# A change to a kernel

A Trainium2 kernel in raw Bass. Each change is traced through the code before it is run; then its result is given, and at the end why.

## The inputs

From the reference program:

~~~python
D_MODEL = 1024
BATCH = 1
SEQ = 256
DEPTH = 2
HEAD_DIM = 64
D_ATTN = D_MODEL // 2
ATTN_HEADS = D_ATTN // HEAD_DIM
Q_BLOCK = 128
D_CONV = D_MODEL // 4
CONV_K = 3
D_POOL = D_MODEL // 4
POOL_WINDOWS = (2, 4, 8, 16)
POOL_GROUPS = len(POOL_WINDOWS)
POOL_GROUP_DIM = D_POOL // POOL_GROUPS
POOL_OUT_DIM = D_MODEL // POOL_GROUPS
N_BRANCHES = 3
D_FF = -(-8 * D_MODEL // (3 * 256)) * 256
EPS = 1e-6
IN_SIZES = (D_ATTN, D_ATTN, D_ATTN, ATTN_HEADS, D_CONV, D_CONV, D_CONV, D_POOL, N_BRANCHES * D_MODEL)
D_IN = sum(IN_SIZES)
IN_SPLITS = tuple(int(v) for v in np.cumsum(IN_SIZES)[:-1])
N_MIXERS = 2
N_MLA_LAYERS = (DEPTH + 1) // 2
N_DIL_LAYERS = DEPTH // 2
MLA_HEADS = 16
MLA_NOPE = 64
MLA_ROPE = 32
MLA_QK = MLA_NOPE + MLA_ROPE
MLA_V = 64
Q_LORA = 3 * D_MODEL // 8
KV_LORA = D_MODEL // 4
MLA_IN = Q_LORA + KV_LORA + MLA_ROPE
ROPE_THETA = 10000.0
DIL_GROUPS = ((128, 1), (512, 4), (2048, 16))
N_DIL_GROUPS = len(DIL_GROUPS)
DIL_HEADS = 16
N_MOD = 6
def setup_inputs(seed=0):
    out = dict(first_inputs(seed))
    for name, value in second_inputs(seed + 1).items():
        if name != "x":
            out[name + "_2"] = value
    return out
def setup_inputs(seed=0):
    import zlib
    import numpy as np
    out = dict(_drawn_inputs(seed))
    spreads = {}
    factors = {'q_norm_g': 8.0,
     'k_norm_g': 8.0,
     'norm_ffn_g': 3.127,
     'norm_mix_2': 8.0,
     'norm_mlp_2': 2.954,
     'mla_g_qa_2': 8.0,
     'mla_w_qb_2': 3.361,
     'mla_g_kva_2': 8.0,
     'mla_g_q_2': 8.0,
     'mla_g_k_2': 8.0,
     'dil_g_q_2': 8.0,
     'dil_g_k_2': 8.0,
     'rel_bias_2': 8.0}
    for name, (base, spread) in spreads.items():
        noise = np.random.default_rng([zlib.crc32(name.encode()), seed]).standard_normal(out[name].shape)
        drawn = base * np.exp(spread * noise) if base else spread * noise
        out[name] = jnp.asarray(drawn.astype(out[name].dtype))
    for name, factor in factors.items():
        out[name] = (out[name] * factor).astype(out[name].dtype)
    return out
~~~

## The kernel

This version passes the check below. Parts that the changes do not touch are left out, as marked.

~~~python
from contextlib import ExitStack
import concourse.bass as bass
from concourse import mybir
F32 = mybir.dt.float32
F32R = mybir.dt.float32r
BF16 = mybir.dt.bfloat16
I32 = mybir.dt.int32
ALU = mybir.AluOpType
ACT = mybir.ActivationFunctionType
AX = mybir.AxisListType.X
P = 128
S = 256
TT = S // P
D = 1024
# ... lines 15 to 26 left out
DH = 16
NG = 3
# ... lines 29 to 42 left out
NU = S // 8
# ... lines 44 to 52 left out
def host_constants():
# ... lines 54 to 62 left out
    c["dilmask"] = dil.reshape(TT, P, NG * S)
# ... lines 64 to 80 left out
def block_pair(nc, ins, out):
    A = ins
    with ExitStack() as ctx:
        def sem(name):
            return ctx.enter_context(nc.semaphore(name))
        def sb(name, shape, dt=F32, at=None):
            return (at or ctx).enter_context(nc.sbuf_tensor(name, shape, dt))
        bias_dram = nc.dram_tensor("bias_scratch", (TT, DH, P, NG * S), F32, kind="Internal").ap()
# ... lines 89 to 106 left out
        gain2 = sb("gain2", [P, DEPTH, 2, DK])
        cosn, sinn = sb("cosn", [P, TT, 16]), sb("sinn", [P, TT, 16])
        poolw = sb("poolw", [P, 2, S])
        gq8 = sb("gq8", [P, 8])
        nmax, zsum, rz = (sb(n, [P, 2, TT]) for n in ("nmax", "zsum", "rz"))
        mx = sb("mx", [P, 2, TT])
        def c_mix(l): return 8 * l
        def c_ffn(l): return 16 + 8 * l
        def c_psc(l): return 32 + 8 * l
        def c_mix2(l): return 48 + 8 * l
        def c_mlp2(l): return 64 + 8 * l
        def c_conv(l, j): return 80 + 6 * l + 2 * j
        C_COND, C_QA, C_KVA = 92, 100, 103
        def b_ada(l): return 48 * l
        B_Q1, B_K1, B_DQ, B_DK, B_MQ, B_MK = 96, 98, 100, 103, 106, 107
        with ExitStack() as ph:
            rowA, rowB = sb("rowA", [NA_ROWS, P], at=ph), sb("rowB", [NB_ROWS, P], at=ph)
            pos_t = sb("pos_t", [P, TT], I32, ph)
            posf = sb("posf", [P, TT], at=ph)
            freq = sb("freq", [P, 16], at=ph)
            ang = sb("ang", [P, 6, TT * 16], at=ph)
            angi = sb("angi", [P, TT * 16], I32, ph)
        with ExitStack() as ph:
            sq1 = sb("sq1", [P, D], at=ph)
            xn1 = sb("xn1", [P, TT, D], at=ph)
        with ExitStack() as ph:
            gates = sb("gates", [P, 24, S], at=ph)
            qT1, kT1 = sb("qT1", [P, 4, S], at=ph), sb("kT1", [P, 4, S], at=ph)
            V1 = sb("V1", [P, TT, DA], at=ph)
            zf, tf = sb("zf", [H1, S], at=ph), sb("tf", [H1, S], at=ph)
            mf, ncum = sb("mf", [H1, S], at=ph), sb("ncum", [H1, S], at=ph)
            zero8 = sb("zero8", [H1, S], at=ph)
            sqh = [sb(f"sqh{i}", [P, 512], at=ph) for i in range(2)]
            qn = [sb(f"qn{i}", [P, TT, 256], at=ph) for i in range(2)]
            cxs, cbs = sb("cxs", [P, 2, S], at=ph), sb("cbs", [P, 2, S], at=ph)
            zc = sb("zc", [P, 2, S + 2], at=ph)
            cva, cvb = sb("cva", [P, 2, S], at=ph), sb("cvb", [P, 2, S], at=ph)
            pu, s2, s4 = (sb(n, [P, 2, S + PAD], at=ph) for n in ("pu", "s2", "s4"))
            s8, s16 = (sb(n, [P, S + PAD], at=ph) for n in ("s8", "s16"))
            pd = sb("pd", [P, 2, S], at=ph)
            L1, P1 = ([sb(f"{n}{i}", [P, 3 * P], at=ph) for i in range(2)] for n in ("L1_", "P1_"))
            PT1 = [sb(f"PT1_{i}", [P, 3 * P], at=ph) for i in range(2)]
            mg = gates[:, 2 * DK:3 * DK, :]
            mt = [sb(f"mt{i}", [P, 2, S], at=ph) for i in range(2)]
        with ExitStack() as ph:
            sqf = sb("sqf", [P, D], at=ph)
            xnf = sb("xnf", [P, TT, D], at=ph)
            ada_raw = [sb(f"ada_raw{i}", [P, D], at=ph) for i in range(AR)]
            ada_tmp = [sb(f"ada_tmp{i}", [P, D], at=ph) for i in range(2)]
            ada_acc = sb("ada_acc", [P, 3 * D], at=ph)
            sg = [sb(f"sg{i}", [P, 2, S], at=ph) for i in range(2)]
            dmask = sb("dmask", [P, NG, S], at=ph)
            posb = sb("posb", [96, S], I32, ph)
            hi16, lo16 = sb("hi16", [96, S], at=ph), sb("lo16", [96, S], at=ph)
            ihi, ilo = sb("ihi", [96, S], I32, ph), sb("ilo", [96, S], I32, ph)
            relk, relq = sb("relk", [96, S], at=ph), sb("relq", [96, S], at=ph)
            thr = sb("thr", [96, 1], at=ph)
            stepmat = sb("stepmat", [32, 96], at=ph)
            relb = sb("relb", [32, NG * DH], at=ph)
            dres = sb("dres", [96, 3, NG * DH], at=ph)
# ... lines 167 to 173 stand in the diff
        with ExitStack() as ph:
            lat = sb("lat", [P, TT, 672], at=ph)
            latn = sb("latn", [P, TT, 640], at=ph)
            q96 = sb("q96", [P, TT, MH * MQK], at=ph)
            rt = sb("rt", [P, 4, TT * MH * 16], at=ph)
            qTm, kTm = sb("qTm", [MQK, MH, S], at=ph), sb("kTm", [MQK, MH, S], at=ph)
            Vm = sb("Vm", [P, TT, MH * 64], at=ph)
            krope = sb("krope", [P, TT, MROPE], at=ph)
            sq96 = sb("sq96", [P, MH * MQK], at=ph)
        with ExitStack() as ph:
            Pm = [sb(f"Pm{i}", [P, TT, S], at=ph) for i in range(3)]
            PTm = [sb(f"PTm{i}", [P, TT, S], at=ph) for i in range(2)]
            gbc0 = sb("gbc0", [P, D], at=ph)
            gy0 = [sb(f"gy0_{i}", [P, TT, 256], at=ph) for i in range(2)]
        with ExitStack() as ph:
            sqd = sb("sqd", [P, D], at=ph)
            xnd = sb("xnd", [P, TT, D], at=ph)
        with ExitStack() as ph:
            qTd, kTd = ([sb(f"{n}{i}", [P, NG, 2, S], at=ph) for i in range(2)] for n in ("qTd", "kTd"))
            Vd = [sb(f"Vd{i}", [P, NG, TT, 256], at=ph) for i in range(2)]
            sqh2 = [sb(f"sqh2_{i}", [P, 512], at=ph) for i in range(2)]
            qn2 = [sb(f"qn2_{i}", [P, TT, 256], at=ph) for i in range(2)]
            biasb = [sb(f"biasb{i}", [P, TT, NG * S], at=ph) for i in range(2)]
            Ld = [sb(f"Ld{i}", [P, TT, NG * S], at=ph) for i in range(2)]
            PTd = sb("PTd", [P, NG, TT, S], at=ph)
            gbc = sb("gbc", [P, D], at=ph)
            gy1 = [sb(f"gy1_{i}", [P, TT, 256], at=ph) for i in range(2)]
        with ExitStack() as ph:
            sqp = sb("sqp", [P, D], at=ph)
            xnp = sb("xnp", [P, TT, D], at=ph)
            rl = [sb(f"rl{i}", [P, 2, S], at=ph) for i in range(2)]
            gbc2 = sb("gbc2", [P, D], at=ph)
            gy2 = sb("gy2", [P, 512], at=ph)
            ada_raw2 = [sb(f"ada_raw2_{i}", [P, D], at=ph) for i in range(AR)]
            ada_tmp2 = [sb(f"ada_tmp2_{i}", [P, D], at=ph) for i in range(2)]
            ada_acc2 = [sb(f"ada_acc2_{i}", [P, 3 * D], at=ph) for i in range(2)]
            ada_rawv = [sb(f"ada_rawv{i}", [P, D], at=ph) for i in range(AV)]
        bank = [ctx.enter_context(nc.psum_tensor(f"bank{i}", [P, 512], F32)) for i in range(WB + AB)]
        s_raw = [sem(f"raw_arrived{i}") for i in range(RAW)]
        s_hi, s_lo = sem("high_part_ready"), sem("low_part_ready")
        s_w, s_a, s_acc = sem("projection_summed"), sem("attention_summed"), sem("down_chunk_added")
        drained = [sem(f"bank_drained{i}") for i in range(WB + AB)]
        s_rows, s_const, s_set = sem("rows_loaded"), sem("constants_loaded"), sem("memsets_done")
        s_cols, s_ropein, s_rope = sem("columns_ready"), sem("angles_ready"), sem("rope_ready")
        s_x = sem("x_loaded")
        s_ss, s_ms, s_rstd, s_xn = sem("squares_summed"), sem("mean_square_ready"), sem("rstd_ready"), sem("x_normed")
        s_hhi, s_hlo = sem("h_high_ready"), sem("h_low_ready")
        s_sq = sem("head_squares_ready")
        s_z, s_zt, s_cum = sem("forget_logit_ready"), sem("forget_softplus_ready"), sem("forget_sum_ready")
        s_cv, s_cvhi, s_cvlo = sem("conv_ready"), sem("conv_high_ready"), sem("conv_low_ready")
        s_pd = sem("pool_ready")
        s_nmax, s_exp, s_rz = sem("row_max_ready"), sem("exp_ready"), sem("row_sum_inverted")
        s_athi = sem("attn_high_ready")
        s_hidhi, s_hidlo = sem("hidden_high_ready"), sem("hidden_low_ready")
# ... lines 228 to 234 stand in the diff
        s_roped, s_sum96, s_hid32 = sem("heads_rotated"), sem("head96_squares_summed"), sem("hidden_ready")
        s_adav = [sem(f"ada_arrived_vector{i}") for i in range(AV)]
        s_adastep = sem("ada_vector_step")
        s_x2, s_mg = sem("x_updated"), sem("branches_merged")
        s_dc, s_ac, s_pc = sem("vector_step"), sem("scalar_step"), sem("pool_step")
        s_out = sem("out_stored")
        chunks, chunk_at, names = [], {}, []
        def chunk(name, src):
            chunk_at[name] = len(chunks)
            names.append(name)
            chunks.append(src)
        def kmajor(w, c0, n):
            return w[:, c0:c0 + n].rearrange("(k p) n -> p k n", p=P)
        for l in range(DEPTH):
            w_in = A["w_in"][l]
            chunk(("F", l), kmajor(w_in, F_AT, P))
            for n, c0 in (("Q", 0), ("K", DA), ("V", 2 * DA)):
                for c in range(2):
                    chunk((n, l, c), kmajor(w_in, c0 + 256 * c, 256))
            for n, c0 in (("PX", PX_AT), ("CX", CX_AT), ("CC", CC_AT), ("CB", CB_AT)):
                chunk((n, l), kmajor(w_in, c0, 256))
            for c in range(12):
                chunk(("G", l, c), kmajor(w_in, G_AT + 256 * c, 256))
            chunk(("CO", l), kmajor(A["w_conv_out"][l], 0, D))
            for c in range(2):
                chunk(("AO", l, c), kmajor(A["w_attn_out"][l], 512 * c, 512))
            for c in range(4):
                chunk(("WO", l, c), kmajor(A["w_o"][l], 256 * c, 256))
            for c in range(NF1 + 1):
                if c < NF1:
                    chunk(("GT", l, c), kmajor(A["w_ffn_in"][l], 256 * c, 256))
                    chunk(("UP", l, c), kmajor(A["w_ffn_in"][l], FF1 + 256 * c, 256))
                if c:
                    chunk(("DN", l, c - 1), kmajor(A["w_ffn_out"][l][256 * (c - 1):256 * c, :], 0, D))
        for i in range(DEPTH):
            if i == 0:
                for c in range(3):
                    chunk(("LI", c), kmajor(A["mla_w_in_2"][0], 256 * c, min(256, 672 - 256 * c)))
                for c in range(4):
                    chunk(("QB", c), kmajor(A["mla_w_qb_2"][0], 384 * c, 384))
                for c in range(2):
                    chunk(("KV", c), kmajor(A["mla_w_kvb_2"][0], D * c, D))
                for c in range(4):
                    chunk(("MO", 0, c), kmajor(A["mla_w_o_2"][0], 256 * c, 256))
            else:
                for j in range(4):
                    for g in range(NG):
                        for n in range(3):
                            chunk(("D", j, g, n), kmajor(A["dil_w_in_2"][0], (3 * g + n) * D + 256 * j, 256))
                for c in range(4):
                    chunk(("MO", 1, c), kmajor(A["dil_w_o_2"][0], 256 * c, 256))
            for c in range(NF2 + 1):
                if c < NF2:
                    chunk(("M1", i, c), kmajor(A["mlp_w1_2"][i], 256 * c, 256))
                if c:
                    chunk(("M2", i, c - 1), kmajor(A["mlp_w2_2"][i][256 * (c - 1):256 * c, :], 0, D))
        def view(buf, c):
            kk, n = chunks[c].shape[1:]
            return buf[:, 0:kk * n].rearrange("p (k n) -> p k n", k=kk)
        h_done, n_pairs = {}, 0
# ... lines 295 to 315 left out
        def dilated(project, scores, exps, turn_probs, values, turn_pair, ready):
            left = [("D", j, g, m3) for j in range(DH // HB) for g in range(NG) for m3 in range(3)]
# ... lines 318 to 321 left out
            ahead(0, 3 * NG)
            for j in range(DH // HB):
# ... lines 324 to 336 left out
                ahead(j + 1, 3 * NG)
# ... lines 338 to 340 left out
        def _(pe):
# ... lines 342 to 369 left out
            def feature_major(name, w, cols, a_hi, a_lo, k0, kk):
                bk = begin("w", name)
                for t, c0 in enumerate(cols):
                    for k in range(kk):
                        m = mm3(bk[:, S * t:S * t + S], w[0][:, k, c0:c0 + P], w[1][:, k, c0:c0 + P],
                                a_hi[:, k0 + k, :], a_lo[:, k0 + k, :], k == 0, k == kk - 1)
                end(m, name)
            def token_major(name, w, c0, nc_, a_hi, a_lo, k0, kk, toks=(0, 1)):
                bk = begin("w", name)
                for i, t in enumerate(toks):
                    for k in range(kk):
                        m = mm3(bk[:, 256 * i:256 * i + nc_], a_hi[:, k0 + k, P * t:P * t + P],
                                a_lo[:, k0 + k, P * t:P * t + P], w[0][:, k, c0:c0 + nc_], w[1][:, k, c0:c0 + nc_],
# ... lines 383 to 436 left out
            for l in range(DEPTH):
# ... lines 438 to 528 left out
                norm(2 * l + 1, xnf)
# ... lines 530 to 532 left out
                end(pe.matmul(bk[0:96, 0:NG * DH], stepmat[:, :], relb[:, :], start=True, stop=True), ("steps", l))
                accs = None
                def biases(u):
                    if u >= NU:
                        return
                    pe.wait_ge(s_g, NU * l + u + 1)
                    bk = begin("w", ("B", l, u))
                    gb = Gst[(NU * l + u) % 2]
# ... lines 541 to 663 left out
            def scores(j, i):
                u = unitd(HB * j + i)
                r0, pr = 64 * (i % 2), i // 2
                for g in range(NG):
# ... lines 668 to 672 left out
            def turn_probs(j, i):
                u = unitd(HB * j + i)
                pe.wait_ge(s_exp, 2 * u + 2)
                for g in range(NG):
# ... lines 677 to 683 left out
            def values(j, i):
                u = unitd(HB * j + i)
                for g in range(NG):
                    emptied(pe, ("T", u, g))
                head_out(u, lambda kt: Vd[j % 2][:, kt // 2, kt % 2, HD * i:HD * i + HD],
                         lambda kt, t: PTd[:, kt // 2, kt % 2, P * t:P * t + P], (range(2 * NG),) * 2)
            def ready(j):
                for g in range(NG):
# ... lines 692 to 838 left out
        def _(act):
# ... lines 840 to 907 left out
            for l in range(DEPTH):
# ... lines 909 to 933 left out
                       .then_inc(drain_sem(("V", l, c)), 1)
                    if c == 0:
                        qk_out(3)
                for nm in ("PX", "CX", "CC", "CB"):
                    split_ahead((nm, l))
                    if nm == "CC":
                        continue
                    dst = {"PX": pu[:, :, PAD:], "CX": cxs[:, :, :], "CB": cbs[:, :, :]}[nm]
                    bk = full(act, (nm, l))
                    act.activation(dst, bk[:, :].rearrange("p (a s) -> p a s", a=2), ACT.Copy)\
                       .then_inc(drain_sem((nm, l)), 1)
                g = 0
                def gate(c):
                    split_ahead(("G", l, c))
                    bk = full(act, ("G", l, c))
                    act.activation(gates[:, 2 * c:2 * c + 2, :], bk[:, :].rearrange("p (a s) -> p a s", a=2), ACT.Tanh,
                                   scale=0.5).then_inc(drain_sem(("G", l, c)), 1)
                segs = ((0, P), (P, 3 * P))
                for i in range(H1 + 3):
                    if i < H1:
                        u = unit1(l, i)
                        if i >= 2:
                            full(act, ("T", u - 2))
                        exps(u, lambda t: L1[u % 2][:, segs[t][0]:segs[t][1]], lambda t: P1[u % 2][:, segs[t][0]:segs[t][1]])
                    if g < 12:
                        gate(g)
                        g += 1
                    if 1 <= i <= H1:
                        u = unit1(l, i - 1)
                        bk = full(act, ("T", u))
                        act.activation(PT1[u % 2][:, :], bk[:, 0:3 * P], ACT.Copy).then_inc(drain_sem(("T", u)), 1)
                    if g < 12 and i % 4 == 0:
                        gate(g)
                        g += 1
                    if i >= 4 and i % 2 == 0:
                        at_high(unit1(l, i - 4) // 2, (i - 4) // 2)
                while g < 12:
                    gate(g)
                    g += 1
                act.wait_ge(s_cv, l + 1)
                act.activation(aT_hi[:, 4:6, :], cvb[:, :, :], ACT.Copy).then_inc(s_cvhi, 1)
                split_ahead(("CO", l))
                split_ahead(("AO", l, 0))
                split_ahead(("AO", l, 1))
                for kp in range(4):
                    act.wait_ge(s_mg, 4 * l + kp + 1)
                    h_high(0, mg[:, 2 * kp:2 * kp + 2, :], hT_hi[:, 2 * kp:2 * kp + 2, :], 2, 0.5)
                for c in range(4):
                    split_ahead(("WO", l, c))
                norm_sums(2 * l + 1, sqf)
                norm_high(2 * l + 1)
                act.wait_ge(s_xn, 2 * (2 * l + 1) + 2)
                for dst, src in ((posb[:, :], A["positions_2"][0:1, :].broadcast_to([96, S])), (thr[:, :], A["thr"]),
                                 (stepmat[:, :], A["stepmat"]), (relb[:, :], A["rel_bias_2"]),
                                 (dmask[:, :, :], A["dilmask"][l].rearrange("p (g s) -> p g s", g=NG))):
                    act.dma_start(dst, src).then_inc(s_bin, 16)
                def store_biases(units):
                    for u in units:
                        if u >= 0 and u % 4 == 3:
                            emptied(act, ("B", l, u))
# ... lines 994 to 1000 stand in the diff
                        split_ahead(("GT", l, c))
                        bk = full(act, ("GT", l, c))
                        if c >= 2:
                            emptied(act, ("UP", l, c - 2))
                        act.activation(sg[c % 2][:, :, :], bk[:, :].rearrange("p (a s) -> p a s", a=2), ACT.Silu)\
                           .then_inc(drain_sem(("GT", l, c)), 1)
                        store_biases([3 * c - 1])
                        split_ahead(("UP", l, c))
                        store_biases([3 * c])
                        emptied(act, ("UP", l, c))
                        if c >= 3:
                            act.wait_ge(*chunk_done[chunk_at[("DN", l, c - 3)]])
                        act.activation(aT_hi[:, 2 * (c % 3):2 * (c % 3) + 2, :], h32[c % 2][:, :, :], ACT.Copy)\
# ... lines 1014 to 1020 stand in the diff
                    act.activation(dst[:, 512 * half:512 * half + 512], bk[:, :], ACT.Copy)\
                       .then_inc(drain_sem(("gb", e, half)), 1)
            def wo(i):
                for c in range(4):
                    split_ahead(("MO", i, c))
            def mlp(i):
                norm_sums(5 + 2 * i, sqp)
                norm_high(5 + 2 * i)
                gate_rows(2 * i + 1, gbc2)
                for c in range(NF2 + 1):
                    if c < NF2:
                        split_ahead(("M1", i, c))
                        bk = full(act, ("M1", i, c))
                        if c >= 2:
                            act.wait_ge(s_hid32, NF2 * i + c - 1)
                        act.activation(rl[c % 2][:, :, :], bk[:, :].rearrange("p (a s) -> p a s", a=2), ACT.Relu)\
                           .then_inc(drain_sem(("M1", i, c)), 1)
                        act.wait_ge(s_hid32, NF2 * i + c + 1)
                        if c >= 3:
                            act.wait_ge(*chunk_done[chunk_at[("M2", i, c - 3)]])
                        act.activation(aT_hi[:, 2 * (c % 3):2 * (c % 3) + 2, :], h32[c % 2][:, :, :], ACT.Copy)\
                           .then_inc(s_hidhi, 1)
                    if c:
                        split_ahead(("M2", i, c - 1))
            norm_sums(4, sqm)
            norm_high(4)
            for c in range(3):
                split_ahead(("LI", c))
                w = min(256, 672 - 256 * c)
                bk = full(act, ("LI", c))
                act.activation(lat[:, :, 256 * c:256 * c + w], bk[:, :].rearrange("p (t n) -> p t n", t=TT)[:, :, 0:w],
                               ACT.Copy).then_inc(drain_sem(("LI", c)), 1)
            emptied(act, ("LI", 0))
            emptied(act, ("LI", 1))
            for t in range(TT):
                for n, (a, b) in enumerate(((0, QL), (QL, QL + KVL))):
                    ins = act.activation(sq96[:, a:b], lat[:, t, a:b], ACT.Square,
                                         accum_out=ss[:, 0, 2 * t + n:2 * t + n + 1])
                    if (t, n) == (1, 1):
                        ins.then_inc(s_latss, 1)
                    else:
                        link(ins)
            norm_high(0, "latT", 3)
            for c in range(4):
                split_ahead(("QB", c))
                for t in range(TT):
                    bk = full(act, ("QB", c, t))
                    act.activation(q96[:, t, 384 * c:384 * c + 384], bk[:, 0:384], ACT.Copy)\
                       .then_inc(drain_sem(("QB", c, t)), 1)
            def squares96(n):
                act.wait_ge(s_roped, n + 1)
                for t in range(TT):
                    if n or t:
                        act.wait_ge(s_sum96, 2 * n + t)
                    act.activation(sq96[:, :], q96[:, t, :], ACT.Square).then_inc(s_sq96, 1)
            def turned96(what, dst, col):
                for hp in range(MH // 2):
                    bk = full(act, (what, hp))
                    act.activation(dst[:, 2 * hp:2 * hp + 2, :], bk[0:MQK, :].rearrange("p (a s) -> p a s", a=2),
                                   ACT.Copy, scale=col).then_inc(drain_sem((what, hp)), 1)
# ... lines 1081 to 1116 left out
            def bias_load(n):
                if n >= 2:
                    act.wait_ge(s_nmax, unitd(n - 2) + 1)
                act.dma_start(biasb[n % 2][:, :, :], bias_dram[:, n, :, :].rearrange("t p k -> p t k"))\
                   .then_inc(s_bld[n % 2], 16)
# ... lines 1122 to 1127 left out
                               scale=col).then_inc(drain_sem(("qkT", r)), 1)
            def project(chunk_name):
                _, j, g, m3 = chunk_name
                split_ahead(chunk_name)
                if m3 < 2:
                    r = 8 + 6 * j + 2 * g + m3
                    head_squares(chunk_name, r, sqh2[r % 2])
                else:
                    bk = full(act, chunk_name)
                    act.activation(Vd[j % 2][:, g, :, :], bk[:, :].rearrange("p (t n) -> p t n", t=TT), ACT.Copy)\
                       .then_inc(drain_sem(chunk_name), 1)
                if todo:
                    qk_out(*todo.pop(0))
                if m3 < 2:
                    todo.append((j, g, m3))
            def head_exps(j, i):
                u = unitd(HB * j + i)
                exps(u, lambda t: Ld[u % 2][:, t, :], lambda t: Ld[u % 2][:, t, :])
                if HB * j + i + 2 < DH:
                    bias_load(HB * j + i + 2)
            def turn_probs(j, i):
                u = unitd(HB * j + i)
                for g in range(NG):
                    bk = full(act, ("T", u, g))
                    act.activation(PTd[:, g, :, :], bk[:, :].rearrange("p (a s) -> p a s", a=2), ACT.Copy)\
                       .then_inc(drain_sem(("T", u, g)), 1)
            for n in range(2):
                bias_load(n)
            dilated(project, idle, head_exps, turn_probs, idle,
                    lambda j, p: at_high(unitd(HB * j + 2 * p) // 2, 2 * j + p), idle)
            gate_rows(2, gbc)
            wo(1)
            mlp(1)
        @block.vector
        def _(dve):
            steps, split_next, e = [0], [0], [0]
            def link(ins):
                steps[0] += 1
                ins.then_inc(s_dc, 1)
                dve.wait_ge(s_dc, steps[0])
            def split_ahead(name, ahead=2):
                while split_next[0] <= min(chunk_at[name] + ahead, len(chunks) - 1):
                    c = split_next[0]
                    split_next[0] += 1
                    dve.wait_ge(s_hi, c + 1)
                    dve.tensor_tensor(view(wlo[c % SPL], c), view(raw[c % RAW], c), view(whi[c % SPL], c).bitcast(F32),
                                      ALU.subtract).then_inc(s_lo, 1)
            def mean_square(src, width, n):
                i = e[0]
                e[0] += 1
                dve.tensor_scalar(ms[:, i % 2, 0:width], src, 1.0 / n, EPS, ALU.mult, ALU.add).then_inc(s_ms, 1)
                return i
            def rms(src, width, n):
                i = mean_square(src, width, n)
                dve.wait_ge(s_rstd, i + 1)
                return rstd[:, i % 2, :]
            def norm(ev, xn):
                dve.wait_ge(s_ss, 2 * ev + 2)
                r = rms(ss[:, 0, 0:TT], TT, D)
                for t in range(TT):
                    dve.tensor_scalar(xn[:, t, :], x[:, t, :], r[:, t:t + 1], None, ALU.mult).then_inc(s_xn, 1)
# ... lines 1189 to 1198 stand in the diff
            hc = [0]
            def h_low(src, dst_lo, dst_hi, scale=None):
                hc[0] += 1
                dve.wait_ge(s_hhi, hc[0])
                if scale is None:
                    dve.tensor_tensor(dst_lo, src, dst_hi.bitcast(F32), ALU.subtract).then_inc(s_hlo, 1)
                else:
                    dve.scalar_tensor_tensor(out=dst_lo, in0=src, scalar=scale, in1=dst_hi.bitcast(F32), op0=ALU.mult,
                                             op1=ALU.subtract).then_inc(s_hlo, 1)
            def norm_out(names, gain, shift, tiles):
                for kp, nm in enumerate(names):
                    bk = full(dve, nm)
                    w = min(2, tiles - 2 * kp)
                    for i in range(w):
                        k = 2 * kp + i
                        b = bk[:, S * i:S * i + S]
                        if shift is None:
                            ins = dve.tensor_scalar(h32[kp % 2][:, i, :], b, gain(k), None, ALU.mult)
                        else:
                            ins = dve.tensor_scalar(h32[kp % 2][:, i, :], b, gain(k), shift(k), ALU.mult, ALU.add)
                        if i < w - 1:
                            link(ins)
                    ins.then_inc(drain_sem(nm), 1)
                    h_low(h32[kp % 2][:, 0:w, :], hT_lo[:, 2 * kp:2 * kp + w, :], hT_hi[:, 2 * kp:2 * kp + w, :])
            unfinished = []
            def finish_head_norm():
                if not unfinished:
                    return
                i, job, r, buf = unfinished.pop(0)
                dve.wait_ge(s_rstd, i + 1)
                rr = rstd[:, i % 2, :]
                bk = full(dve, job)
                if r >= 2:
                    full(dve, ("qkT", r - 2))
                dve.tensor_tensor(buf[:, :, :].rearrange("p t (h n) -> p (t h) n", n=HD),
                                  bk[:, :].rearrange("p (a n) -> p a n", n=HD),
                                  rr[:, 0:8].unsqueeze(2).broadcast_to([P, 8, HD]), ALU.mult)\
                   .then_inc(drain_sem(job), 1)
            def begin_head_norm(job, r, sqbuf, buf):
                dve.wait_ge(s_sq, r + 1)
                dve.tensor_reduce(ss[:, 1, 0:8], sqbuf[:, :].rearrange("p (a n) -> p a n", n=HD), AX, ALU.add)\
                   .then_inc(s_hn, 1)
                dve.wait_ge(s_hn, r + 1)
                unfinished.append((mean_square(ss[:, 1, 0:8], 8, HD), job, r, buf))
            def invert_sums(u):
                dve.wait_ge(s_exp, 2 * u + 2)
                if u >= 2:
                    emptied(dve, ("O", u - 2))
                dve.reciprocal(rz[:, u % 2, :], zsum[:, u % 2, :]).then_inc(s_rz, 1)
            def scale_out(u):
                bk = full(dve, ("O", u))
                dve.wait_ge(s_rz, u + 1)
                dve.tensor_tensor(h32[u // 2 % 2][:, 0, :].rearrange("p (t n) -> p t n", t=TT)[:, :, HD * (u % 2):HD * (u % 2) + HD],
                                  bk[:, 0:TT * HD].rearrange("p (t n) -> p t n", t=TT),
                                  rz[:, u % 2, :].unsqueeze(2).broadcast_to([P, TT, HD]), ALU.mult)\
                   .then_inc(drain_sem(("O", u)), 1)
            def at_low(pair, k):
                bk = full(dve, ("OT", pair))
                dve.wait_ge(s_athi, pair + 1)
                dve.tensor_tensor(aT_lo[:, k, :], bk[:, 0:S], aT_hi[:, k, :].bitcast(F32), ALU.subtract)\
# ... lines 1259 to 1301 left out
            for l in range(DEPTH):
# ... lines 1303 to 1410 left out
                    split_ahead(nm)
                    bk = full(dve, nm)
                    xs = x[:, :, 256 * c:256 * c + 256]
                    dve.tensor_tensor(xs, xs, bk[:, :].rearrange("p (t n) -> p t n", t=TT), ALU.add).then_inc(drain_sem(nm), 1)
                norm(2 * l + 1, xnf)
                norm_out([("nrm", 2 * l + 1, kp) for kp in range(4)], lambda k: colA[:, c_ffn(l) + k:c_ffn(l) + k + 1], None, DK)
                dve.wait_ge(s_bin, BIN * (l + 1))
                link(dve.tensor_single_scalar(ihi[:, :], posb[:, :], 16, ALU.arith_shift_right))
                link(dve.tensor_single_scalar(ilo[:, :], posb[:, :], 65535, ALU.bitwise_and))
                link(dve.tensor_copy(hi16[:, :], ihi[:, :]))
                link(dve.tensor_copy(lo16[:, :], ilo[:, :]))
                link(dve.tensor_scalar(relk[:, :], hi16[:, :], hi16[:, 0:1], 65536.0, ALU.subtract, ALU.mult))
                link(dve.tensor_scalar(relq[:, :], lo16[:, :], lo16[:, 0:1], None, ALU.subtract))
                link(dve.tensor_tensor(relk[:, :], relk[:, :], relq[:, :], ALU.add))
                link(dve.tensor_scalar(relq[:, :], relk[:, :], thr[:, 0:1], None, ALU.add))
                bk = full(dve, ("steps", l))
                dve.tensor_copy(dres[:, 0, :], bk[0:96, 0:NG * DH]).then_inc(drain_sem(("steps", l)), 1)
                emptied(dve, ("steps", l))
                for n in range(3):
                    link(dve.tensor_copy(dpart[:, n, :], dres[:, n, :]))
                    if n < 2:
                        link(dve.tensor_tensor(dres[:, n + 1, :], dres[:, n, :], dpart[:, n, :], ALU.subtract))
                    link(dve.tensor_copy(dsel[32 * n:32 * n + 32, :], dpart[32 * n:32 * n + 32, n, :]))
                def steps_of(u):
                    if u >= NU:
                        return
                    if u >= 2:
                        full(dve, ("B", l, u - 2))
                    dve.tensor_tensor(Gst[(NU * l + u) % 2][:, :, :],
                                      relk[:, 8 * u:8 * u + 8].unsqueeze(2).broadcast_to([96, 8, P]),
                                      relq[:, P * l:P * l + P].unsqueeze(1).broadcast_to([96, 8, P]), ALU.is_ge)\
                       .then_inc(s_g, 1)
                steps_of(0)
                for c in range(NF1 + 1):
                    if c < NF1:
                        split_ahead(("GT", l, c))
                        steps_of(3 * c + 1)
                        if c:
                            bias_out(l, 3 * c - 1)
                        split_ahead(("UP", l, c))
                        steps_of(3 * c + 2)
                        bias_out(l, 3 * c)
                        emptied(dve, ("GT", l, c))
                        nm = ("UP", l, c)
                        bk = full(dve, nm)
                        dve.tensor_tensor(h32[c % 2][:, :, :], bk[:, :].rearrange("p (a s) -> p a s", a=2), sg[c % 2][:, :, :],
                                          ALU.mult).then_inc(drain_sem(nm), 1)
                        emptied(dve, nm)
                        dve.wait_ge(s_hidhi, NF1 * l + c + 1)
                        sl = 2 * (c % 3)
                        dve.tensor_tensor(aT_lo[:, sl:sl + 2, :], h32[c % 2][:, :, :], aT_hi[:, sl:sl + 2, :].bitcast(F32),
                                          ALU.subtract).then_inc(s_hidlo, 1)
                    if c:
                        split_ahead(("DN", l, c - 1))
                    if c < NF1:
                        steps_of(3 * c + 3)
                        bias_out(l, 3 * c + 1)
                for q in range(4):
                    nm = ("DN", l, "sum", q)
                    t, half = divmod(q, 2)
# ... lines 1471 to 1477 stand in the diff
                norm_out([("nrm", ev, kp) for kp in range(4)], lambda k: gain2[:, i, which, k:k + 1],
                         lambda k: mods[:, i, 24 * which + k:24 * which + k + 1], DK)
            def wo(i):
                emptied(dve, ("gb", 2 * i, 1))
                emptied(dve, ("gb", 2 * i, 0))
                for c in range(4):
                    nm = ("MO", i, c)
                    split_ahead(nm)
                    bk = full(dve, nm)
                    y = (gy0, gy1)[i][c % 2]
                    rows = (gbc0, gbc)[i]
                    dve.tensor_tensor(y[:, :, :], bk[:, :].rearrange("p (t n) -> p t n", t=TT),
                                      rows[:, 256 * c:256 * c + 256].unsqueeze(1).broadcast_to([P, TT, 256]), ALU.mult)\
                       .then_inc(drain_sem(nm), 1)
                    emptied(dve, nm)
                    xs = x[:, :, 256 * c:256 * c + 256]
                    link(dve.tensor_tensor(xs, xs, y[:, :, :], ALU.add))
                dve.tensor_copy(mx[:, 0, :], mx[:, 0, :]).then_inc(s_x2, 1)
            def ada_step(q):
                k, cb = divmod(q, 3)
                dve.wait_ge(s_adav[q % AV], 16 * (q // AV + 1))
                acc, w = ada_acc2[1][:, D * cb:D * cb + D], ada_rawv[q % AV][:, :]
                if q >= 3:
                    dve.wait_ge(s_adastep, q - 2)
                    ins = dve.scalar_tensor_tensor(out=acc, in0=w, scalar=csil[:, k:k + 1], in1=acc, op0=ALU.mult, op1=ALU.add)
                else:
                    ins = dve.tensor_scalar(acc, w, csil[:, k:k + 1], None, ALU.mult)
                ins.then_inc(s_adastep, 1)
            def mlp(i):
                norm2(5 + 2 * i, i, 1, xnp)
                for c in range(NF2 + 1):
                    if c < NF2:
                        nm = ("M1", i, c)
                        split_ahead(nm)
                        emptied(dve, nm)
                        dve.tensor_tensor(h32[c % 2][:, :, :], rl[c % 2][:, :, :], rl[c % 2][:, :, :], ALU.mult)\
                           .then_inc(s_hid32, 1)
                        dve.wait_ge(s_hidhi, 2 * NF1 + NF2 * i + c + 1)
                        sl = 2 * (c % 3)
                        dve.tensor_tensor(aT_lo[:, sl:sl + 2, :], h32[c % 2][:, :, :], aT_hi[:, sl:sl + 2, :].bitcast(F32),
                                          ALU.subtract).then_inc(s_hidlo, 1)
                    if c:
                        split_ahead(("M2", i, c - 1))
                    if i == 0 and c >= 2:
                        for q in range(2 * (c - 2), min(2 * (c - 2) + 2, NP_ADA)):
                            ada_step(q)
                emptied(dve, ("gb", 2 * i + 1, 1))
                for q in range(4):
                    nm = ("M2", i, "sum", q)
                    t, half = divmod(q, 2)
                    bk = full(dve, nm)
                    dve.tensor_tensor(gy2[:, :], bk[:, :], gbc2[:, 512 * half:512 * half + 512], ALU.mult)\
                       .then_inc(drain_sem(nm), 1)
                    emptied(dve, nm)
                    xs = x[:, t, 512 * half:512 * half + 512]
                    ins = dve.tensor_tensor(xs, xs, gy2[:, :], ALU.add)
                    if i == DEPTH - 1:
                        ins.then_inc(s_final, 1)
                        dve.wait_ge(s_final, q + 1)
                    else:
# ... lines 1538 to 1623 left out
            def scores(j, i):
                n = HB * j + i
                u = unitd(n)
                dve.wait_ge(s_bld[n % 2], 16 * (n // 2 + 1))
                if n >= 2:
                    full(dve, ("T", u - 2, NG - 1))
                for g in range(NG):
# ... lines 1631 to 1633 left out
                for g in range(NG):
# ... lines 1635 to 1663 left out
~~~

## The check

Each version is built for the chip and then run in the instruction-level simulator with its race detector on. The run must end, and the outputs must be finite and agree with the reference within bounds. A version can fail by a data race, a semaphore race, a deadlock, NaN or inf, wrong values, a read of memory that it has not written, or a refusal by the build. The simulator fills memory that was never written with NaN and refuses most reads of bytes that still belong to an earlier tile. The race detector takes semaphore waits and drains, with what follows from them, as order. Queue order serves between TensorE's matmuls and transposes, except in the row-tile case below; on another engine it does not order a compute instruction's write after an earlier compute instruction's read, whatever the distance. It also counts as data races, when nothing orders them, two engines on one PSUM bank and 32-partition quadrant, reads included; two matmuls from different row tiles of one tiling mode into one bank and quadrant; and two Pool instructions in which different Q7 cores both read or both write the same 16 partitions, the cores being counted from each operand's start partition. A wait on an engine's compute instruction covers its earlier compute instructions. Most reads of SBUF or PSUM bytes last written under another tensor's name are refused, padding included.

## Change 1, to the kernel above

~~~diff
--- before.py
+++ after.py
@@ -167,7 +167,9 @@
             dpart = sb("dpart", [96, 3, NG * DH], BF16, ph)
             dsel = sb("dsel", [96, NG * DH], BF16, ph)
             Gst = [sb(f"Gst{i}", [96, 8, P], BF16, ph) for i in range(2)]
-            stage = sb("stage", [P, NG * DH, 32], at=ph)
+            stage0 = sb("stage0", [P, NG * DH, 32], at=ph)
+            stage = [stage0[:, :, :], xnf[:, :, :].rearrange("p t n -> p (t n)")[:, 0:NG * DH * 32]
+                     .rearrange("p (a k) -> p a k", k=32)]
         with ExitStack() as ph:
             sqm = sb("sqm", [P, D], at=ph)
             xnm = sb("xnm", [P, TT, D], at=ph)
@@ -228,7 +230,7 @@
         s_ada = [sem(f"ada_arrived{i}") for i in range(AR)]
         s_adaused, s_adasum, s_csil = sem("ada_piece_used"), sem("ada_summed"), sem("cond_ready")
         s_bin, s_bprep, s_step, s_g = sem("bias_inputs_loaded"), sem("bias_prep"), sem("bucket_steps_ready"), sem("steps_built")
-        s_bout, s_bld = sem("bias_stored"), [sem(f"bias_loaded{i}") for i in range(2)]
+        s_bout, s_bld = [sem(f"bias_stored{i}") for i in range(2)], [sem(f"bias_loaded{i}") for i in range(2)]
         s_mods, s_latn, s_q96, s_sq96 = sem("mods_ready"), sem("latent_normed"), sem("heads_normed"), sem("head96_squares")
         s_poolw, s_set0, s_freq = sem("pool_weights_loaded"), sem("rows_cleared"), sem("frequencies_loaded")
         s_final, s_latss, s_hn = sem("result_ready"), sem("latent_squares_summed"), sem("head_squares_summed")
@@ -994,7 +996,8 @@
                             k0 = 32 * (u // 4)
                             for g in range(NG):
                                 act.dma_start(bias_dram[l, :, :, S * g + k0:S * g + k0 + 32].rearrange("h p k -> p h k"),
-                                              stage[:, DH * g:DH * g + DH, :]).then_inc(s_bout, 16)
+                                              stage[(NU * l + u) // 4 % 2][:, DH * g:DH * g + DH, :])\
+                                   .then_inc(s_bout[(NU * l + u) // 4 % 2], 16)
                 for c in range(NF1 + 1):
                     store_biases([3 * c - 2])
                     if c < NF1:
@@ -1014,7 +1017,8 @@
                            .then_inc(s_hidhi, 1)
                     if c:
                         split_ahead(("DN", l, c - 1))
-                act.wait_ge(s_bout, 16 * NG * NU // 4 * (l + 1))
+                for i in range(2):
+                    act.wait_ge(s_bout[i], 16 * NG * NU // 8 * (l + 1))
             def gate_rows(e, dst):
                 for half in range(2):
                     bk = full(act, ("gb", e, half))
@@ -1189,10 +1193,11 @@
             def bias_out(l, u):
                 nm = ("B", l, u)
                 bk = full(dve, nm)
-                if u % 4 == 0 and (l or u):
-                    dve.wait_ge(s_bout, 16 * NG * (NU * l + u) // 4)
+                m = (NU * l + u) // 4
+                if u % 4 == 0 and m >= 2:
+                    dve.wait_ge(s_bout[m % 2], 16 * NG * (m // 2))
                 k0 = 8 * (u % 4)
-                dve.tensor_tensor(stage[:, :, k0:k0 + 8].rearrange("p (g h) k -> p g h k", g=NG),
+                dve.tensor_tensor(stage[m % 2][:, :, k0:k0 + 8].rearrange("p (g h) k -> p g h k", g=NG),
                                   bk[:, 0:8 * NG * DH].rearrange("p (k g h) -> p g h k", k=8, g=NG),
                                   dmask[:, :, 8 * u:8 * u + 8].unsqueeze(2).broadcast_to([P, NG, DH, 8]), ALU.add)\
                    .then_inc(drain_sem(nm), 1)
@@ -1471,7 +1476,8 @@
                     bk = full(dve, nm)
                     xs = x[:, t, 512 * half:512 * half + 512]
                     dve.tensor_tensor(xs, xs, bk[:, :], ALU.add).then_inc(drain_sem(nm), 1)
-                dve.wait_ge(s_bout, 16 * NG * NU // 4 * (l + 1))
+                for i in range(2):
+                    dve.wait_ge(s_bout[i], 16 * NG * NU // 8 * (l + 1))
                 mods_half(l)
             def norm2(ev, i, which, xn):
                 norm(ev, xn)
~~~

### Trace

1. The hunks in order.
 - Allocation: `stage` becomes a list. Slot 0 is `stage0`, the old size in the old place. Slot 1 is the first `NG * DH * 32` elements of `xnf`.
 - Semaphores: `s_bout` becomes two semaphores.
 - Scalar queue `store_biases`: source and increment are indexed by `(NU * l + u) // 4 % 2`.
 - Scalar end of layer: two waits at `16 * NG * NU // 8 * (l + 1)`.
 - Vector `bias_out`: group number m, a wait only for m >= 2, destination `stage[m % 2]`.
 - Vector end of layer: two waits before `mods_half(l)`.

2. Size and shape of slot 1. `xnf` is [128, 2, 1024], 2048 floats per partition. The view takes 3*16*32 = 1536 of them, and `(a k)` with k=32 gives a=48, the shape of `stage0`. The merge of t and n is contiguous. `stage[m % 2][:, :, k0:k0 + 8]` has step 32 over 48 rows; splitting 48 into g, h = 3, 16 is regular. Partitions stay in dim 0. Both list items are access patterns and are sliced again in both users. Operand dtypes are float32 in SBUF as before, and PSUM is read as the single PSUM input `bk`. The DMA reads [128, 16, 32] from the slot into a destination [p, h, k] of 128 x 16 x 32. Legal. No bytes are added, so no later buffer moves.

3. Semaphore arithmetic. NU = 32, so each layer has 8 groups, four per parity, each of three DMAs worth 16. Per parity and layer that is 4*48 = 192, and `16 * NG * NU // 8` = 16*3*32/8 = 192. The end waits are 192 for l=0 and 384 for l=1, exactly the totals.

4. The reuse wait, run by hand.
 - m=0 (u=0) and m=1 (u=4): no wait.
 - m=2 (u=8): `s_bout[0] >= 48*1`, meaning group 0 landed.
 - m=3: `s_bout[1] >= 48`, group 1.
 - m=7 (u=28): `s_bout[1] >= 144`, groups 1, 3, 5.
 - m=8 (l=1, u=0): `s_bout[0] >= 192`, groups 0, 2, 4, 6.
 - m=15: `s_bout[1] >= 336`, seven groups 1 to 13.
 
 The index on the scalar side at u=3 is 3//4 = 0, at u=7 it is 1, and at l=1, u=3 it is 35//4 = 8, parity 0. Both sides agree.

5. Can a later DMA's partial increments fill the count for an earlier one? The Trainium skill's DMA page warns of this when two DMAs in flight share a semaphore. Group m+2 is issued only after `emptied(act, ("B", l, u))` for its last unit, whose vector instruction follows the wait for group m. So at any moment only one group of a parity is in flight, and its wait asks for the full 48 more. Groups m and m+1 may fly together, but on different semaphores and from different bytes. With one semaphore this would have been a hole; the split closes it.

6. Is the transposes' read of `xnf` finished before slot 1 is first written? The vector engine writes `xnf` in `norm(2 * l + 1, xnf)`. Then `norm_out` takes all four `("nrm", 2 * l + 1, kp)` jobs with `bk = full(dve, nm)`, two feature tiles of 256 tokens each, eight tiles altogether. Waiting on the four results covers every TensorE read of `xnf`. The first slot 1 write is in `bias_out(l, 4)`, far later in vector program order. The scalar side of the norm takes its squares into `sqf`, and no printed later line reads `xnf` under its normal meaning. The PE lines 530-532 and those after 541 are left out; the norm body there is not seen.

7. Write after write on the vector engine: `norm` writes `xnf` and increments `s_xn`; the transposes need those values, and `full` comes back to the vector engine. That chain orders the old write before the new one without relying on queue order.

8. The next layer. `norm(3, xnf)` overwrites bytes that group 7's DMAs read. Group 7 goes out at u=31, reached by `store_biases([3 * c - 2])` with c=11: D_FF is 2816, taken as NF1 = 11. The vector engine waits `s_bout[1] >= 192` before leaving layer 0, so `norm(3, xnf)` is ordered.

9. Overlaid phases are a sharper question: `xnf` bytes now stay in use until the last store, longer than before. Taking the phases as one reused stack, `sqf` holds 4 KiB and `xnf` the next 8 KiB. At those bytes lie `xn1`, part of `gates` (24 KiB), later `xnm`, `lat`, `latn` and perhaps the start of `q96`. `xn1` and `xnm` are written by the vector norm, `gates` and `lat` by scalar activations. `latn` is written in left-out lines. Scalar waits both `s_bout` after its `c` loop, before `norm_sums` of the next event; vector waits both before `mods_half`. A Pool or PE-gated writer needs data those two engines make in the new phase; left-out Pool lines cannot be checked. The printed writers are closed.

10. Coverage of the DMA reads. For each group the four units write k0 = 0, 8, 16, 24, eight columns each, over all 48 rows: 32 of 32 columns. Nothing of the slot is read unwritten. The name is `xnf` for both writer and reader in slot 1, with `stage0` in slot 0, so the tensor-name rule holds. The tail 1536 to 2047 is not stored.

11. Is the last vector write seen by the DMA? `emptied(act, ("B", l, u))` with u%4 == 3 waits on that unit's drain increment, which sits on the `tensor_tensor` itself, and the check says such a wait covers earlier instructions of that engine.

12. Deadlock. The former wait at u=4 needed group 0 stored; now u=8 needs it. Each vector wait asks for something older than before, and scalar's waits ask nothing new. At c=1 scalar issues u=3's stores after `store_biases([3 * c])`, and vector reaches u=8 at c=3, `bias_out(l, 3 * c - 1)`. Scalar at c=2 needs from vector only UP and B results already due. No cycle.

13. Does the looser wait take away an order that something else used? Candidates are `h32`, `sg`, `aT_lo`, `Gst` and the banks. `h32[c % 2]` and `aT_lo` follow `s_hidhi` every trip, `aT_hi` follows `chunk_done` for DN c-3, `sg` follows `emptied(act, ("UP", l, c - 2))`, and `Gst` follows `full(dve, ("B", l, u - 2))`. None leans on `s_bout`.

14. DRAM side. Different groups write different 32-column ranges `k0`, different g different 256-column ranges. `bias_load` runs on scalar after waits at 384 on both semaphores, so every store has landed before `bias_dram` is read.

15. Names. The added `for i in range(2)` sits at the end of each layer body; the printed nested functions there take their own arguments. A leftover use of the old scalar `s_bout` or `stage` in left-out lines cannot be seen, and none is printed.

16. Weighing: no fault is found. The riskiest new access is the bias write and store through `xnf`. It is closed at the front by `bk = full(dve, nm)` in `norm_out`, and at the back by `dve.wait_ge(s_bout[i], 16 * NG * NU // 8 * (l + 1))` with its scalar twin. The remaining doubt lies in left-out Pool and PE lines. The forecast is that the version passes.

Verdict before the run: it passes the check (chance of passing: 90 in 100).

### Result

The version passed the check.

## Why change 1 passed

A near version failed with a semaphore race:

~~~text
SemaphoreRace: DVE (I-17179) waits for semaphore $153 bias_stored >= 48, which can be met by Activation (I-14822) (incremented it to 16), Activation (I-14823) (incremented it to 32), Activation (I-14824) (incremented it to 48) and also by Activation (I-14845) (incremented it to 64), Activation (I-14846) (incremented it to 80), Activation (I-14847) (incremented it to 96): on hardware the wait may pass after either.
~~~

From that version to this one:

~~~diff
--- before.py
+++ after.py
@@ -231,5 +231,5 @@
         s_adaused, s_adasum, s_csil = sem("ada_piece_used"), sem("ada_summed"), sem("cond_ready")
         s_bin, s_bprep, s_step, s_g = sem("bias_inputs_loaded"), sem("bias_prep"), sem("bucket_steps_ready"), sem("steps_built")
-        s_bout, s_bld = sem("bias_stored"), [sem(f"bias_loaded{i}") for i in range(2)]
+        s_bout, s_bld = [sem(f"bias_stored{i}") for i in range(2)], [sem(f"bias_loaded{i}") for i in range(2)]
         s_mods, s_latn, s_q96, s_sq96 = sem("mods_ready"), sem("latent_normed"), sem("heads_normed"), sem("head96_squares")
         s_poolw, s_set0, s_freq = sem("pool_weights_loaded"), sem("rows_cleared"), sem("frequencies_loaded")
@@ -997,5 +997,6 @@
                             for g in range(NG):
                                 act.dma_start(bias_dram[l, :, :, S * g + k0:S * g + k0 + 32].rearrange("h p k -> p h k"),
-                                              stage[(NU * l + u) // 4 % 2][:, DH * g:DH * g + DH, :]).then_inc(s_bout, 16)
+                                              stage[(NU * l + u) // 4 % 2][:, DH * g:DH * g + DH, :])\
+                                   .then_inc(s_bout[(NU * l + u) // 4 % 2], 16)
                 for c in range(NF1 + 1):
                     store_biases([3 * c - 2])
@@ -1017,5 +1018,6 @@
                     if c:
                         split_ahead(("DN", l, c - 1))
-                act.wait_ge(s_bout, 16 * NG * NU // 4 * (l + 1))
+                for i in range(2):
+                    act.wait_ge(s_bout[i], 16 * NG * NU // 8 * (l + 1))
             def gate_rows(e, dst):
                 for half in range(2):
@@ -1194,5 +1196,5 @@
                 m = (NU * l + u) // 4
                 if u % 4 == 0 and m >= 2:
-                    dve.wait_ge(s_bout, 16 * NG * (m - 1))
+                    dve.wait_ge(s_bout[m % 2], 16 * NG * (m // 2))
                 k0 = 8 * (u % 4)
                 dve.tensor_tensor(stage[m % 2][:, :, k0:k0 + 8].rearrange("p (g h) k -> p g h k", g=NG),
@@ -1475,5 +1477,6 @@
                     xs = x[:, t, 512 * half:512 * half + 512]
                     dve.tensor_tensor(xs, xs, bk[:, :], ALU.add).then_inc(drain_sem(nm), 1)
-                dve.wait_ge(s_bout, 16 * NG * NU // 4 * (l + 1))
+                for i in range(2):
+                    dve.wait_ge(s_bout[i], 16 * NG * NU // 8 * (l + 1))
                 mods_half(l)
             def norm2(ev, i, which, xn):
~~~

The easiest break was the reuse wait in `bias_out`. With two staging slots, group 1's DMAs can be issued before group 0's have landed. The near version counted both on one semaphore. Its wait at m=2, `16 * NG * (m - 1)` = 48, was meant for group 0's increments to 16, 32 and 48. The message says group 1's increments to 64, 80 and 96 could meet it too.

Here each store increments `s_bout[(NU * l + u) // 4 % 2]`, and `dve.wait_ge(s_bout[m % 2], 16 * NG * (m // 2))` waits on the same parity. The next group of that parity is stored only after vector writes that stand behind this wait, so it cannot help meet the wait. The values run 48 for m=2 and 3, 144 for m=7, 192 for m=8 and 336 for m=15. The layer ends ask 192 and 384 on each semaphore.

The deciding rule is in the message and in the Trainium skill's DMA page: increments of two DMAs in flight can fill one count, so each in-flight slot that is waited for on its own needs its own semaphore. The old kernel's single semaphore was safe because it waited for every earlier group before refilling `stage`. The borrowed `xnf` bytes are guarded by `bk = full(dve, nm)` in `norm_out` and by the layer-end waits.

The trace in hindsight. The forecast was right. Step 5 decided it: it saw the shared-count danger and showed that one semaphore "would have been a hole", which is what the near version's run reported. The counts of steps 3, 4, 8 and 14 recount correctly. Step 12 is false in "Each vector wait asks for something older than before": the layer-end waits still cover all eight groups of the layer, 192 per parity where one count asked 384; the claim holds only for the waits in `bias_out`. No deadlock follows. Steps 6, 9 and 11 leaned on left-out TensorE and Pool lines or on the unprinted bodies of `full` and `emptied`; the pass settles those doubts for the simulator, and a chip run is not run.

To carry over. When a change turns one DMA staging buffer into two, check whether a reuse wait for the older group can be filled by the newer group's completions, and whether each slot has its own semaphore with counts that carry on across layers.
